# A change to a kernel

A Trainium2 kernel in raw Bass. Each change is traced through the code before it is run; then its result is given, and at the end why.

## The inputs

From the reference program:

~~~python
D_MODEL = 1024
BATCH = 1
SEQ = 1024
DEPTH = 2
N_META = 16
HEAD_DIM = 64
RWKV_HEADS = 8
RWKV_WIDTH = RWKV_HEADS * HEAD_DIM
DECAY_LORA = 64
ICLR_LORA = 64
GATE_LORA = 160
GN_EPS = 64e-5
MLA_HEADS = 8
QK_NOPE_DIM = 64
QK_ROPE_DIM = 32
V_HEAD_DIM = 64
Q_LORA_RANK = 256
KV_LORA_RANK = 256
ROPE_THETA = 10000.0
ATTN_BLOCK = 128
MLA_WIDTH = MLA_HEADS * V_HEAD_DIM
D_FF = 2816
CONV_WIDTH = 3
N_BRANCHES = 2
RWKV_COLS = 3 * RWKV_WIDTH + DECAY_LORA + ICLR_LORA + GATE_LORA
MLA_COLS = Q_LORA_RANK + KV_LORA_RANK + QK_ROPE_DIM
GATE_COLS = N_BRANCHES * D_MODEL
IN_COLS = RWKV_COLS + MLA_COLS + GATE_COLS
DEEPNORM_ALPHA = float((2 * DEPTH) ** 0.25)
DEEPNORM_BETA = float((8 * DEPTH) ** -0.25)
LN_EPS = 1e-5
RMS_EPS = 1e-6
kernel_name = "hybrid_rwkv7_mla_convffn_deepnorm"
~~~

The reference program's inputs, by name, type and shape:

~~~text
x: float32 [1, 1024, 1024]
meta_tokens: float32 [16, 1024]
ln_in_g: float32 [1024]
ln_in_b: float32 [1024]
w_in: float32 [2, 1024, 4416]
mu_shift: float32 [2, 1824]
w0: float32 [2, 512]
w_lora_up: float32 [2, 64, 512]
a0: float32 [2, 512]
a_lora_up: float32 [2, 64, 512]
g_lora_up: float32 [2, 160, 512]
k_k: float32 [2, 512]
k_a: float32 [2, 512]
r_k: float32 [2, 8, 64]
lnx_g: float32 [2, 512]
lnx_b: float32 [2, 512]
q_norm_g: float32 [2, 256]
w_uq: float32 [2, 256, 768]
kv_norm_g: float32 [2, 256]
w_uk: float32 [2, 256, 512]
w_uv: float32 [2, 256, 512]
w_proj_rwkv: float32 [2, 512, 1024]
w_proj_mla: float32 [2, 512, 1024]
w_out: float32 [2, 1024, 1024]
ln1_g: float32 [2, 1024]
ln1_b: float32 [2, 1024]
w_up: float32 [2, 1024, 5632]
conv_w: float32 [2, 3, 5632]
conv_b: float32 [2, 5632]
w_down: float32 [2, 2816, 1024]
ln2_g: float32 [2, 1024]
ln2_b: float32 [2, 1024]
~~~

## The kernel

This version passes the check below. Parts that the changes do not touch are left out, as marked.

~~~python
import itertools
import math
from contextlib import ExitStack
import concourse.bass as bass
from concourse import mybir
F32 = mybir.dt.float32
F32R = mybir.dt.float32r
ACT = mybir.ActivationFunctionType
ALU = mybir.AluOpType
AX = mybir.AxisListType
P = 128
DM = 1024
# ... lines 13 to 16 left out
KD = DM // P
# ... lines 18 to 38 left out
FF = 2816
FT = FF // P
TD = T // 2
TQ = TD // 2
KF = FT // 2
MF = KD // 2
ORDER = (1, 3, 5, 6, 7, 4, 2)
RING = 14
NU = len(ORDER) * MF
# ... lines 48 to 57 left out
    def __init__(self, sem, credit=0, step=1):
        self.sem, self.credit, self.step = sem, credit, step
    def of(self, n):
        return n * self.step + self.credit * self.step
# ... lines 62 to 65 left out
        self.sem, self.names, self.per, self.at = sem, list(names), len(names), 0
# ... lines 67 to 73 left out
    def of(self, i, name, back=0):
        value = i * self.per + (1 - back) * self.per + self.names.index(name) + 1
        assert not isinstance(value, int) or value > 0, (i, name, back)
        return value
class Phase:
# ... lines 79 to 82 left out
    def __enter__(self):
        self.stack = ExitStack()
        self.sems = [self.stack.enter_context(self.nc.semaphore(n, num=self.FIRST + i)) for i, n in enumerate(self.names)]
# ... lines 86 to 94 left out
def build(nc, a, out):
    ds = bass.ds
# ... lines 97 to 104 left out
    def after(name, shape, dt=F32):
# ... lines 106 to 121 left out
    consts = after("consts", [P, 5])
# ... lines 123 to 186 left out
    def split_unit(pool, u, s, loads, loaded, hi_done, split, free, width=1024):
        pool.wait_ge(loaded[s].sem, loaded[s].of(loads))
        pool.wait_ge(*free)
        nc.gpsimd.tensor_tensor(w_hi[s][:, 0:width], w_raw[s][:, 0:width], consts[:, 4:5].broadcast_to([P, width]), ALU.mult).then_inc(hi_done.sem, 1)
        pool.wait_ge(hi_done.sem, hi_done.of(u + 1))
        nc.gpsimd.tensor_tensor(w_lo[s][:, 0:width], w_raw[s][:, 0:width], w_hi[s][:, 0:width],
                                ALU.subtract).then_inc(split.sem, 1)
    def split_next(pool, u, hi_done, lo_done, width=1024):
        nc.gpsimd.tensor_tensor(w_hi[u][:, 0:width], w_raw[u][:, 0:width], consts[:, 4:5].broadcast_to([P, width]), ALU.mult).then_inc(hi_done, 1)
        pool.wait_ge(hi_done, u + 1)
        nc.gpsimd.tensor_tensor(w_lo[u][:, 0:width], w_raw[u][:, 0:width], w_hi[u][:, 0:width], ALU.subtract).then_inc(lo_done, 1)
# ... lines 198 to 201 left out
    def kview(kt, w=P):
        return lambda raw: raw[:, 0:kt * w].rearrange("p (k n) -> p k n", k=kt)
# ... lines 204 to 255 left out
    with Phase(nc, "const_loaded", "inv_loaded", "act_steps", "dve_steps", "pool_steps", "pe_tr", "pe_rows", "rows_loaded", "first0_in", "first1_in", "ident_in", "first_up", "diag_zero", "diag_in",
# ... lines 257 to 261 left out
        acts, dves, pools = Steps(act_s, act_names), Steps(dve_s, dve_names), Steps(pool_s, pool_names)
        rows_n = [0]
        @block.sync
        def _(sp):
# ... lines 266 to 268 left out
            for i in range(1, NC):
                sp.dma_start(tok[:, i, :], a["x"][0, i * CH - META:(i + 1) * CH - META, :]).then_inc(tok_loaded[i], 16)
                if i == 5:
                    for u in range(2):
                        sp.dma_start(kview(KD)(w_raw[u]), first_unit(0, u)).then_inc(first_in[u], 16)
            sp.wait_ge(dves.sem, dves.of(0, f"zero{DEPTH - 1}"))
            for n in range(DEPTH):
# ... lines 276 to 291 left out
                sp.dma_start(kview(KD)(w_raw[n]), first_unit(0, 2 + n)).then_inc(first_in[n], 16)
# ... lines 293 to 468 left out
    def layer(l):
# ... lines 470 to 489 left out
        tiles = [("qn", 0), ("qn", 1), ("qn", 2), ("qn", 3), ("ra", 0), ("rb", 0), ("ra", 1), ("rb", 1),
# ... lines 491 to 503 left out
        with Phase(nc, "raw0_loaded", "raw1_loaded", "hi_done", "split", "used", "act_steps", "dve_steps", "pe_tile",
# ... lines 505 to 515 left out
            def _(sp):
# ... lines 517 to 521 left out
                sp.dma_start(corner[full, rest], a["c_causal"][0:1, CH - n:CH].broadcast_to([CH, n])).then_inc(corner_in, 16)
# ... lines 523 to 575 left out
            def _(pool):
                for n in range(2):
                    nc.gpsimd.tensor_tensor(w_hi[n][:, :], w_raw[1 - n][:, :], consts[:, 4:5].broadcast_to([P, 1024]), ALU.mult).then_inc(hi_done, 1)
                    pool.wait_ge(hi_done, n + 1)
                    nc.gpsimd.tensor_tensor(w_lo[n][:, :], w_raw[1 - n][:, :], w_hi[n][:, :], ALU.subtract).then_inc(split, 1)
# ... lines 581 to 628 left out
            def _(act):
# ... lines 630 to 656 left out
                for c in range(0, NC, 2):
                    act.wait_ge(up_tile, len(tiles) + c + 1)
# ... lines 659 to 662 left out
            def _(dve):
# ... lines 664 to 692 left out
                for c in range(1, NC, 2):
                    dve.wait_ge(up_tile, len(tiles) + c + 1)
# ... lines 695 to 746 left out
        with Phase(nc, "pe_steps", "act_steps", "dve_steps", "qk00_in", "qk01_in", "qk10_in", "qk11_in", "v00_in", "v01_in", "v10_in", "v11_in", "y0_stored", "pads",
# ... lines 748 to 760 left out
            def _(sp):
# ... lines 762 to 780 left out
                for u in range(2):
                    sp.dma_start(kview(KD)(w_raw[u]), w_in_v[:, :, 3 * RW + u * P:3 * RW + (u + 1) * P]).then_inc(next_in, 16)
# ... lines 783 to 971 left out
        with Phase(nc, "raw0_loaded", "raw1_loaded", "hi_done", "split", "used", "act_pre", "dve_pre",
# ... lines 973 to 982 left out
            def _(sp):
# ... lines 984 to 995 left out
                for s in range(2):
                    sp.wait_ge(split.sem, split.of(nt + s + 1))
                    sp.dma_start(kview(KD)(w_raw[s]), w_in_v[:, :, GATE0 + s * P:GATE0 + (s + 1) * P]).then_inc(first_in[s], 16)
# ... lines 999 to 1001 left out
            def _(pool):
                used.give(pool)
                pool.sem_inc(hi_done.sem, 2)
                with pool.Fori(0, nt // 2) as i:
                    for s in range(2):
                        split_unit(pool, i * 2 + (2 + s), s, i + 1, loaded, hi_done, split, (used.sem, used.of(i * 2 + (1 + s))))
# ... lines 1008 to 1123 left out
        with Phase(nc, "raw0_loaded", "raw1_loaded", "pe_steps", "act_steps", "dve_steps",
# ... lines 1125 to 1135 left out
            def _(sp):
                def weights(u):
                    if u >= 3:
                        sp.wait_ge(dves.sem, dves.of(0, f"lo{u - 2}"))
                    sp.dma_start(kview(KD)(w_raw[u % 2]), w_in_v[:, :, GATE0 + u * P:GATE0 + (u + 1) * P]).then_inc(raw_in[u % 2].sem, 16)
# ... lines 1141 to 1439 left out
        with Phase(nc, "pe_steps", "act_steps", "dve_steps", "chunk0_in", "chunk1_in", "chunk2_in", "inv0_in", "inv1_in", "zeros") as (block, sm):
# ... lines 1441 to 1615 left out
            def _(dve):
# ... lines 1617 to 1657 left out
                def state_update(c):
# ... lines 1659 to 1663 left out
                    for e in range(2):
                        rows, cols = slice(e * HD, (e + 1) * HD), slice(e * HD, (e + 1) * HD)
                        mine(f"h{c}a{e}")
                        dves.did(tt(st_bd[rows, :, cols], st_bd[rows, :, cols], decay[rows, :, c:c + 1].broadcast_to([HD, RT, HD]), ALU.mult), f"h{c}b{e}")
# ... lines 1668 to 1727 left out
        early_hi = place("early_hi", [P, 1024], F32R, low_at + (4 * TP + 31) // 32 * 32 + 32)
        early_lo = place("early_lo", [P, 1024], F32R, low_pair_at)
        early_raw = place("early_raw", [P, 1024], F32, low_pair_at)
# ... lines 1731 to 1733 left out
        cv = {(x_, i): cv_last if (x_, i) == ("v", 1) else after(f"cv_{x_}{i}", [P, TP]) for i in range(2) for x_ in "gv"}
        lsq_end = cursor[0]
        PAIR = 4 * TD
        dw_bytes = 4 * KF * P
# ... lines 1738 to 1742 left out
        def down_slot(name, at):
            return (place(f"{name}_hi", [P, KF * P], F32R, at), place(f"{name}_lo", [P, KF * P], F32R, at + dw_bytes),
                    place(f"{name}_raw", [P, KF * P], F32, at + dw_bytes))
        wsum = [place(f"wsum{i}", [P, 4, MF * P], F32, base + 8192 * i) for i in range(2)]
# ... lines 1747 to 1751 left out
        xq = place("xq", [P, KF, TD], F32, 16512)
        zq = place("zq", [P, KF, TD], F32, 16512 + KF * PAIR)
        ring_c, raws_c = pieces("ring_c", 5, 16512 + 2 * KF * PAIR)
        assert 16512 + 2 * KF * PAIR + 10 * PAIR <= w_at
        yq = place("yq", [P, KF, TD], F32, TOP)
        ring_d, _ = pieces("ring_d", 2, TOP + KF * PAIR)
        assert TOP + KF * PAIR + 4 * PAIR <= 229344
        ring_e, _ = pieces("ring_e", 1, low_at + (4 * TP + 31) // 32 * 32 + 32)
        ring = ring_a + ring_b + ring_c + ring_d + ring_e
        assert len(ring) == RING
        slots = [slot_c, down_slot("slot_a", w_at), down_slot("slot_b", w_at + 2 * dw_bytes)]
        assert w_at + 4 * dw_bytes <= w_end
        def ring_slot(x, k):
            return ring[(x * KF + k) % RING]
        lsq = [cv["g", 0], cv["v", 0]]
# ... lines 1767 to 1807 left out
        def shifted_act(act, n):
# ... lines 1809 to 1811 left out
            for k in range(KD):
# ... lines 1813 to 1815 left out
                elif k == KD - 1:
# ... lines 1817 to 1832 left out
        def deviate(dve, n, j):
            if j == 0:
                dve.wait_ge(n.act.sem, n.act.of(0, f"cc{NB - 1}"))
            n.dve.did(nc.vector.tensor_tensor(acc[:, j, :], acc[:, j, :], c_mean[:, :], ALU.subtract), f"d{j}")
# ... lines 1837 to 1841 left out
        def shifted_dve(dve, n):
            stt = nc.vector.scalar_tensor_tensor
            def corrected(k):
                n.dve.did(nc.vector.tensor_tensor(acc[:, k, :], d_last[:, :] if k == KD - 1 else acc[:, k, :], delta[:, :], ALU.subtract), f"s{k}")
# ... lines 1846 to 1848 left out
            n.dve.did(nc.vector.tensor_tensor(d_last[:, :], acc[:, KD - 1, :], c_mean[:, :], ALU.subtract), f"d{KD - 1}")
            dve.wait_ge(n.pe.sem, n.pe.of(0, "mean"))
            n.dve.did(stt(chunks3(delta[:, :]), n.mean_bank, 1.0 / DM, chunks3(c_mean[:, :]), ALU.mult, ALU.subtract), "delta")
# ... lines 1852 to 1856 left out
            n.dve.did(stt(chunks3(lrs[:, :]), n.var_bank, 1.0 / DM, chunks3(dd[:, :]), ALU.mult, ALU.subtract), "v")
# ... lines 1858 to 1861 left out
            for k in range(KD):
# ... lines 1863 to 1867 left out
                n.dve.did(stt(h_lo[:, k, :], acc[:, k, :], vecs[:, n.b_col + k:n.b_col + k + 1], h_hi[:, k, :], ALU.add, ALU.subtract), f"lo{k}")
# ... lines 1869 to 1954 left out
        def norm_dve(dve, n, other=None):
# ... lines 1956 to 1967 left out
            for k in range(KD):
# ... lines 1969 to 1971 left out
                n.dve.did(stt(h_lo[:, k, :], acc[:, k, :], vecs[:, n.b_col + k:n.b_col + k + 1], h_hi[:, k, :], ALU.add, ALU.subtract), f"lo{k}")
        pe_n = [f"{x_}{p}" for p in range(FT) for x_ in "gv"]
        act_n, dve_n = [], []
        for p in range(FT):
            act_n += [f"rg{p}", f"cg{p}"] + ([f"s{p}"] if p == FT - 1 else []) + [f"rv{p}", f"cv{p}"] + ([f"s{p}"] if p < FT - 1 else [])
# ... lines 1977 to 1979 left out
        down_units = [(x, i, j) for x, i in enumerate(ORDER) for j in range(MF)]
        pdn_n, ddn_n = [], []
        for x, i, j in down_units:
            pdn_n += [f"x{i}_{k}" for k in range(KF)] if j == MF - 1 else [f"d{i}_{j}"]
            ddn_n += [f"d{i}_{j}_{q}" for q in range(len(TARGETS[i]))]
        piece_n = [f"{i}_{k}" for i in ORDER for k in range(KF)]
        sum_n = [f"{i}_{k}" for i in ORDER if i in (5, 6, 7, 4) for k in range(KF)]
        def done_name(i, j):
            return f"x{i}_{KF - 1}" if j == MF - 1 else f"d{i}_{j}"
        def taken_name(i, j):
            return f"d{i}_{j}_{len(TARGETS[i]) - 1}"
        def down_bank(u):
            return (6, 0, 2, 4)[u % 4]
        with Phase(nc, "m_raw0_loaded", "m_raw1_loaded", "m_hi_done", "m_split", "m_used", "o_steps", "n1_pe", "n1_act", "n1_dve",
# ... lines 1994 to 1996 left out
                   "f0_out", "f1_out", "wsum0_in", "wsum1_in", "wsum0_out", "wsum1_out", "wsum_steps", "slot0_in", "slot1_in", "slot2_in", "slot_hi", "slot_lo",
                   "piece_hi", "piece_sum", "piece_lo", "ring0_in", "ring1_in", "ring2_in", "ring3_in", "xa_in", "xb_in", "ya_in", "yb_in", "za_in", "zb_in", "early_in", "early_split") as (block, sm):
            m_loaded, m_hi_done, m_split, m_used = stream(sm[0:5])
# ... lines 2000 to 2007 left out
            pdn, ddn = Steps(sm[27], pdn_n), Steps(sm[28], ddn_n)
            f_out, wsum_in, wsum_out = sm[45:47], sm[47:49], sm[49:51]
            sums = Steps(sm[51], [f"{n}{k}" for k in range(KF) for n in ("s1_", "s3_", "s2_", "s4_")])
            slot_in, slot_hi, slot_lo = sm[52:55], Steps(sm[55], [f"w{u}" for u in range(NU)]), Steps(sm[56], [f"w{u}" for u in range(NU)])
            p_hi, p_sum, p_lo = Steps(sm[57], piece_n), Steps(sm[58], sum_n), Steps(sm[59], piece_n)
            ring_in, x_q_in, y_q_in, z_q_in = sm[60:64], sm[64:66], sm[66:68], sm[68:70]
# ... lines 2014 to 2019 left out
            m0s, m1s = Steps(sm[38], ["x", "z0", "z1"]), Steps(sm[39], ["m0", "z0", "lo0", "m1", "z1", "lo1"])
            m_rounded, next_up, first_sum, turned, stored = sm[40:45]
            HALF = KD // 2
            w_rw_v = a["w_proj_rwkv"][l].rearrange("(k p) n -> p k n", p=P)
            w_ml_v = a["w_proj_mla"][l].rearrange("(k p) n -> p k n", p=P)
            w_out_v = a["w_out"][l].rearrange("(k p) n -> p k n", p=P)
            w_up_v = a["w_up"][l].rearrange("(k p) n -> p k n", p=P)
            early_in, early_split = sm[70:72]
            EARLY = 2
            w_dn = a["w_down"][l]
            w_dn_v = w_dn.rearrange("(k p) n -> p k n", p=P)
            UNITS = 2 * FT
            CUTS = ((0, 5), (5, KF))
# ... lines 2033 to 2035 left out
            def turn(u):
                return u - (u > EARLY)
            def unit_at(r):
                return r + (r >= EARLY)
            def up_source(u):
                col = (u % 2) * FF + (u // 2) * P
                return w_up_v[:, :, col:col + P]
            def down_source(i, j):
# ... lines 2044 to 2046 left out
                return w_dn_v[:, kb * KF:(kb + 1) * KF, mb * MF * P + j * P:mb * MF * P + (j + 1) * P]
            def quarter(lo, hi, kb, c):
                return f_d[kb * KF + lo:kb * KF + hi, :, c * TD:(c + 1) * TD].rearrange("k p t -> p k t")
            def piece_source(i, x, k):
                return {1: lambda: ring_slot(x, k)[2], 5: lambda: xq[:, k, :], 6: lambda: xq[:, k, :], 7: lambda: yq[:, k, :],
                        3: lambda: zq[:, k, :], 4: lambda: xq[:, k, :], 2: lambda: zq[:, k, :]}[i]()
            def part(k):
                return 0 if k < CUTS[0][1] else 1
            @block.sync
            def _(sp):
                m_split.give(sp)
# ... lines 2058 to 2061 left out
                def unit(u, s, kt, src):
                    load_unit(sp, u, s, m_loaded, m_split, [(kview(kt), src)])
                for s in range(2):
                    unit(s, s, RT, w_rw_v[:, :, s * P:(s + 1) * P])
# ... lines 2066 to 2071 left out
                with sp.Fori(0, HALF - 1) as i:
                    for s in range(2):
                        unit(i * 2 + (2 + s), s, RT, w_rw_v[:, :, ds(i * (2 * P) + (2 + s) * P, P)])
                    sp.wait_ge(m0s.sem, m0s.of(i, "x"))
                    sp.dma_start(mt[:, :], ymla_d[i + 1]).then_inc(x_in, 16)
                    for s in range(2):
                        gate_row(i + 1, s, 0, (m0s.sem, m0s.of(i, f"z{s}")))
                for s in range(2):
                    unit(KD + s, s, RT, w_ml_v[:, :, s * P:(s + 1) * P])
                for s in range(2):
                    gate_row(0, s, 1, (m0s.sem, m0s.of(HALF - 1, f"z{s}")))
                with sp.Fori(0, HALF - 1) as i:
# ... lines 2084 to 2095 stand in the diff
                    load_unit(sp, max(turn(u), 3) if u >= 2 else u, u % 2, loaded, split, [(kview(KD), up_source(u))])
                def wsum_load(k):
                    b = k % 2
                    if k < 2:
                        sp.wait_ge(m_used.sem, m_used.of(3 * KD))
                    else:
                        sp.wait_ge(wsum_out[b], 16 * (k // 2))
                    for q, (kb, mb) in enumerate(((0, 1), (0, 0), (1, 1), (1, 0))):
                        sp.dma_start(wsum[b][:, q, :], w_dn[(kb * KF + k) * P:(kb * KF + k + 1) * P, mb * MF * P:(mb + 1) * MF * P]).then_inc(wsum_in[b], 16)
# ... lines 2105 to 2108 left out
                def wsums_stored():
                    for b in range(2):
                        sp.wait_ge(wsum_out[b], 16 * ((KF + 1 - b) // 2))
                def f_store(p):
                    sp.wait_ge(dves.sem, dves.of(0, f"f{p}"))
                    sp.dma_start(f_d[p], cv["v", p % 2][:, 0:T]).then_inc(f_out[p % 2], 16)
                def down_unit(u):
                    x, i, j = down_units[u]
                    if u == 0:
                        wsums_stored()
                    elif u == 1:
                        sp.wait_ge(split.sem, split.of(UNITS - 1))
                        sp.wait_ge(pes.sem, pes.of(0, f"g{FT - 1}"))
                    elif u == 2:
                        sp.wait_ge(pes.sem, pes.of(0, f"v{FT - 1}"))
                    else:
                        sp.wait_ge(pdn.sem, pdn.of(0, done_name(*down_units[u - 3][1:])))
# ... lines 2126 to 2131 left out
                for p in range(FT):
# ... lines 2133 to 2135 left out
                    if p >= 2:
                        f_store(p - 2)
                    if 2 <= p < KF + 2:
                        wsum_store(p - 2)
                        if p < KF:
                            wsum_load(p)
                down_unit(0)
                sp.wait_ge(f_out[0], 16 * 6)
                sp.wait_ge(f_out[1], 16 * 5)
                sp.dma_start(raws_a[:, :, :], quarter(0, 5, 0, 0)).then_inc(ring_in[0], 16)
                sp.dma_start(raws_b[:, :, :], quarter(5, 6, 0, 0)).then_inc(ring_in[1], 16)
                f_store(FT - 2)
                down_unit(1)
                sp.wait_ge(pes.sem, pes.of(0, f"v{FT - 1}"))
                sp.dma_start(raws_c[:, 0:2, :], quarter(6, 8, 0, 0)).then_inc(ring_in[2], 16)
                sp.dma_start(raws_c[:, 2:5, :], quarter(8, KF, 0, 0)).then_inc(ring_in[3], 16)
# ... lines 2152 to 2164 stand in the diff
                    if u == 4:
                        for n, (lo, hi) in enumerate(CUTS):
                            sp.dma_start(yq[:, lo:hi, :], quarter(lo, hi, 0, 1)).then_inc(y_q_in[n], 16)
                    if down_units[u][1:] == (7, 1):
                        for n, (lo, hi) in enumerate(CUTS):
                            sp.wait_ge(p_sum.sem, p_sum.of(0, f"7_{hi - 1}"))
                            sp.dma_start(zq[:, lo:hi, :], quarter(lo, hi, 1, 0)).then_inc(z_q_in[n], 16)
                if l + 1 < DEPTH:
                    sp.wait_ge(pdn.sem, pdn.of(0, done_name(2, 1)))
                    for s in range(2):
                        sp.dma_start(kview(KD)(w_raw[s]), first_unit(l + 1, s)).then_inc(next_in[s], 16)
                    for s in range(2):
                        sp.wait_ge(next_lo, s + 1)
                        sp.dma_start(kview(KD)(w_raw[s]), first_unit(l + 1, 2 + s)).then_inc(next_in[s], 16)
# ... lines 2179 to 2191 left out
            def _(pool):
                def weight_sums(k):
# ... lines 2194 to 2197 left out
                    pool.wait_ge(sums.sem, sums.of(0, f"s1_{k}"))
                    sums.did(nc.gpsimd.tensor_tensor(a21, a11, a21, ALU.subtract), f"s3_{k}")
                    pool.wait_ge(sums.sem, sums.of(0, f"s3_{k}"))
                    sums.did(nc.gpsimd.tensor_tensor(a11, a22, a11, ALU.subtract), f"s2_{k}")
                    pool.wait_ge(sums.sem, sums.of(0, f"s2_{k}"))
                    sums.did(nc.gpsimd.tensor_tensor(a12, a12, a11, ALU.subtract), f"s4_{k}")
                m_used.give(pool)
                for s in range(2):
                    split_unit(pool, s, s, 1, m_loaded, m_hi_done, m_split, (m_used.sem, m_used.of(s - 1)), RT * P)
# ... lines 2207 to 2221 stand in the diff
                        pool.wait_ge(n1.dve.sem, n1.dve.of(0, f"d{KD - 1}"))
                    split_unit(pool, r, u % 2, u // 2 + 1 - (u % 2 == 0 and u > EARLY), loaded, hi_done, split,
                               (pes.sem, pes.of(0, pe_n[u - 2 if u != EARLY + 2 else u - 4])) if r >= 2 else (m_used.sem, m_used.of(3 * KD - 1 + u)))
                    if u % 2 and 1 <= u // 2 <= KF:
                        weight_sums(u // 2 - 1)
                for u in range(NU):
                    hi, lo, raw = slots[u % 3]
                    pool.wait_ge(slot_hi.sem, slot_hi.of(0, f"w{u}"))
                    slot_lo.did(nc.gpsimd.tensor_tensor(lo[:, :], raw[:, :], hi[:, :], ALU.subtract), f"w{u}")
                if l + 1 < DEPTH:
                    for s in range(2):
                        pool.wait_ge(next_hi, s + 1)
                        nc.gpsimd.tensor_tensor(w_lo[s][:, :], w_raw[s][:, :], w_hi[s][:, :], ALU.subtract).then_inc(next_lo, 1)
                    pool.wait_ge(next_in[0], 16 * 2)
                    pool.wait_ge(pdn.sem, pdn.of(0, done_name(*down_units[-1][1:])))
                    nc.gpsimd.tensor_tensor(w_hi3[2][:, :], w_raw[0][:, :], consts[:, 4:5].broadcast_to([P, 1024]), ALU.mult).then_inc(next_hi, 1)
                    pool.wait_ge(next_hi, 3)
                    nc.gpsimd.tensor_tensor(w_lo3[2][:, :], w_raw[0][:, :], w_hi3[2][:, :], ALU.subtract).then_inc(next_lo, 1)
            @block.tensor
            def _(pe):
                def up_products(p):
# ... lines 2243 to 2246 left out
                        return
                    for s, x_ in enumerate("gv"):
                        u = 2 * p + s
                        if u == EARLY:
                            pe.wait_ge(early_split, 2)
                            w_h, w_l_ = early_hi, early_lo
                        else:
                            pe.wait_ge(split.sem, split.of(turn(u) + 1))
# ... lines 2255 to 2272 stand in the diff
                        for q, (w, t) in enumerate(((w_h, hi), (w_h, lo), (w_l_, hi))):
                            for c in range(2):
                                last = nc.tensor.matmul(psum[:, b + c, 0:TQ], w[:, k * P:(k + 1) * P], t[:, c * TQ:(c + 1) * TQ],
# ... lines 2276 to 2282 stand in the diff
                def high_ready(k):
                    pe.wait_ge(n1.act.sem, n1.act.of(0, f"hi{k}"))
                def low_ready(k):
                    pe.wait_ge(n1.dve.sem, n1.dve.of(0, f"lo{k}"))
                def mean(j):
                    if j >= 2:
                        pe.wait_ge(gd.sem, gd.of(0, f"c{j - 1}"))
                    gp.did(product32(pset[min(j, 1)], [(head_ones[:, :], y[:, j, :])]), f"M{j}")
# ... lines 2291 to 2306 left out
                for j in range(RT):
                    if j == 0:
                        pe.wait_ge(gd.sem, gd.of(0, f"c{RT - 1}"))
                    elif j == 1:
# ... lines 2311 to 2318 left out
                def merged(u, s, kt, x_hi_, x_lo_, free, ready=None):
                    pe.wait_ge(m_split.sem, m_split.of(u + 1))
                    pe.wait_ge(*free)
                    product(pset[1 - s], kt, wtile(w_hi[s], kt), wtile(w_lo[s], kt), hk(x_hi_), hk(x_lo_), ready).then_inc(m_used.sem, 1)
                def y_ready(k):
                    pe.wait_ge(gd.sem, gd.of(0, f"lo{k}"))
                def m_ready(k):
                    pe.wait_ge(m1s.sem, m1s.of(k // 2, f"lo{k % 2}"))
# ... lines 2327 to 2330 left out
                with pe.Fori(0, HALF - 1) as i:
# ... lines 2332 to 2334 left out
                for s in range(2):
                    merged(KD + s, s, RT, x_hi, x_lo, (m0s.sem, m0s.of(HALF - 1, f"z{s}")), x_ready if s == 0 else None)
                with pe.Fori(0, HALF - 1) as i:
                    for s in range(2):
                        merged(i * 2 + (KD + 2 + s), s, RT, x_hi, x_lo, (m1s.sem, m1s.of(i, f"m{s}")))
                for s in range(2):
                    merged(2 * KD + s, s, KD, m_hi, m_lo, (m1s.sem, m1s.of(HALF - 1, f"m{s}")), m_ready if s == 0 else None)
# ... lines 2342 to 2350 left out
                for i in range(HALF - 2):
                    for s in range(2):
                        merged(i * 2 + (2 * KD + 2 + s), s, KD, m_hi, m_lo, (outs.sem, outs.of(i, f"r{s}")), shift_inside if i * 2 + 2 + s == SHIFT + 1 else None)
                def mean_inside(k):
                    if k == KD - 3:
                        pe.wait_ge(outs.sem, outs.of(HALF - 1, "t0"))
                        mean_of_first(n1)
                for s in range(2):
                    merged(3 * KD - 2 + s, s, KD, m_hi, m_lo, (outs.sem, outs.of(HALF - 2, f"r{s}")), mean_inside if s else None)
                pe.wait_ge(outs.sem, outs.of(HALF - 1, "r1"))
# ... lines 2361 to 2367 stand in the diff
                mean_of_first(n2)
                pe.wait_ge(ddn.sem, ddn.of(0, taken_name(*down_units[-1][1:])))
                norm_pe(pe, n2)
                if l + 1 < DEPTH:
                    pe.wait_ge(next_lo, 2)
                    two_products(w_hi, w_lo, lambda k: pe.wait_ge(n2.act.sem, n2.act.of(0, f"hi{k}")), lambda k: pe.wait_ge(n2.dve.sem, n2.dve.of(0, f"lo{k}")), lambda last, s: last.then_inc(next_up, 1))
                    pe.wait_ge(next_up, 2)
                else:
                    out_pe(pe, n2, turned)
            @block.scalar
            def _(act):
# ... lines 2379 to 2403 left out
                with act.Fori(0, HALF) as i:
                    act.wait_ge(x_in, i * 16 + 16)
                    nc.scalar.activation(x_hi[:, ds(i, 1), :].rearrange("p o t -> p (o t)"), mt[:, :], ACT.Copy).then_inc(x_rounded, 1)
                with act.Fori(0, HALF) as i:
                    for s in range(2):
                        act.wait_ge(m1s.sem, m1s.of(i, f"z{s}"))
                        nc.scalar.activation(m_hi[:, ds(i * 2 + s, 1), :].rearrange("p o t -> p (o t)"), mt[:, :], ACT.Copy).then_inc(m_rounded, 1)
# ... lines 2411 to 2420 left out
                def taken(p, x_):
# ... lines 2422 to 2426 left out
                    if p >= 2 and x_ == "v":
                        act.wait_ge(f_out[tile], 16 * (p // 2))
                    at = V_CW + col * FT + p
                    acts.did(nc.scalar.activation(chunks3(cv[x_, tile][:, :]), pset[col], ACT.Identity,
                                                  scale=vecs[:, at + 4 * FT:at + 4 * FT + 1], bias=vecs[:, at + 6 * FT:at + 6 * FT + 1]), f"c{x_}{p}")
                def gated(p):
                    act.wait_ge(dves.sem, dves.of(0, f"t0g{p}"))
                    acts.did(nc.scalar.activation(cv["g", p % 2][:, :], cv["g", p % 2][:, :], ACT.Silu), f"s{p}")
                def slot_high(u):
                    hi, lo, raw = slots[u % 3]
                    act.wait_ge(slot_in[u % 3], 16 * (u // 3 + 1))
                    slot_hi.did(nc.scalar.activation(hi[:, :], raw[:, :], ACT.Copy), f"w{u}")
                def piece_high(x, k):
                    i = ORDER[x]
# ... lines 2441 to 2446 stand in the diff
                        act.wait_ge(z_q_in[part(k)], 16)
                    elif i == 2:
                        act.wait_ge(z_q_in[part(k)], 32)
                    else:
                        act.wait_ge(p_sum.sem, p_sum.of(0, f"{i}_{k}"))
                    p_hi.did(nc.scalar.activation(ring_slot(x, k)[0], piece_source(i, x, k), ACT.Copy), f"{i}_{k}")
                for p in range(FT):
                    taken(p, "g")
                    if p == FT - 1:
# ... lines 2456 to 2463 left out
                    if p < FT - 1:
                        gated(p)
                for k in range(6, KF):
                    piece_high(0, k)
                slot_high(2)
                for u, (x, i, j) in enumerate(down_units):
                    if x + 1 < len(ORDER):
# ... lines 2471 to 2473 left out
                        if j == 3:
                            for k in range(3, KF):
                                piece_high(x + 1, k)
                    if 3 <= u + 2 < NU:
# ... lines 2478 to 2487 left out
            def _(dve):
                stt = nc.vector.scalar_tensor_tensor
                dves.give(dve)
                ddn.give(dve)
# ... lines 2492 to 2499 left out
                def low(j):
                    dve.wait_ge(ga.sem, ga.of(0, f"hi{j}"))
                    gd.did(nc.vector.tensor_tensor(y_lo[:, j, :], gt[j % 2][:, :], y_hi[:, j, :], ALU.subtract), f"lo{j}")
# ... lines 2503 to 2521 left out
                m1s.give(dve)
                one = lambda ap: ap.rearrange("p o t -> p (o t)")
                with dve.Fori(0, HALF) as i:
                    dve.wait_ge(x_rounded, i + 1)
                    m0s.did(nc.vector.tensor_tensor(one(x_lo[:, ds(i, 1), :]), mt[:, :], one(x_hi[:, ds(i, 1), :]), ALU.subtract), "x")
                    for s in range(2):
                        dve.wait_ge(m_used.sem, m_used.of(i * 2 + (s + 1)))
                        dve.wait_ge(gate_in[s], i * 16 + 16)
                        m0s.did(nc.vector.tensor_tensor(chunks3(one(z[:, ds(i * 2 + s, 1), :])), pset[1 - s], chunks3(gbuf[s][:, :]), ALU.mult), f"z{s}")
                with dve.Fori(0, HALF) as i:
                    for s in range(2):
                        t = ds(i * 2 + s, 1)
                        dve.wait_ge(m_used.sem, m_used.of(i * 2 + (KD + s + 1)))
                        dve.wait_ge(gate_in[s], i * 16 + 16 * (HALF + 1))
                        dve.wait_ge(m1s.sem, m1s.of(i, "lo0") if s else m1s.of(i, "lo1", 1))
                        m1s.did(nc.vector.tensor_tensor(chunks3(mt[:, :]), pset[1 - s], chunks3(gbuf[s][:, :]), ALU.mult), f"m{s}")
                        dve.wait_ge(m1s.sem, m1s.of(i, f"m{s}"))
                        m1s.did(nc.vector.tensor_tensor(mt[:, :], mt[:, :], one(z[:, t, :]), ALU.add), f"z{s}")
                        dve.wait_ge(m_rounded, i * 2 + (s + 1))
                        m1s.did(nc.vector.tensor_tensor(one(m_lo[:, t, :]), mt[:, :], one(m_hi[:, t, :]), ALU.subtract), f"lo{s}")
# ... lines 2542 to 2547 left out
                for k in range(KD):
                    i, s = k // 2, k % 2
                    dve.wait_ge(m_used.sem, m_used.of(2 * KD + k + 1))
# ... lines 2551 to 2567 left out
                dve.wait_ge(outs.sem, outs.of(HALF - 1, "r1"))
# ... lines 2569 to 2572 left out
                def conv(p, x_):
                    c, t, at = cv[x_, p % 2], up[x_, p % 2], V_CW + "gv".index(x_) * FT + p
                    dve.wait_ge(acts.sem, acts.of(0, f"c{x_}{p}"))
                    dves.did(stt(c[:, :], t[:, 1:TP + 1], vecs[:, at + 2 * FT:at + 2 * FT + 1], c[:, :], ALU.mult, ALU.add), f"t1{x_}{p}")
                    dve.wait_ge(dves.sem, dves.of(0, f"t1{x_}{p}"))
                    dves.did(stt(c[:, :], t[:, 0:TP], vecs[:, at:at + 1], c[:, :], ALU.mult, ALU.add), f"t0{x_}{p}")
                def product_of(p):
                    v, g = cv["v", p % 2], cv["g", p % 2]
# ... lines 2581 to 2583 left out
                def piece_low(x, k):
# ... lines 2585 to 2587 left out
                    p_lo.did(nc.vector.tensor_tensor(lo, piece_source(i, x, k), hi, ALU.subtract), f"{i}_{k}")
                def piece_sum(i, k):
                    src = {5: yq, 6: zq, 7: zq, 4: zq}[i]
# ... lines 2591 to 2594 left out
                    elif i == 6:
                        dve.wait_ge(p_lo.sem, p_lo.of(0, f"5_{k}"))
                    elif i == 4:
                        dve.wait_ge(z_q_in[part(k)], 32)
                        dve.wait_ge(p_lo.sem, p_lo.of(0, f"6_{k}"))
                    p_sum.did(nc.vector.tensor_tensor(dst[:, k, :], src[:, k, :], dst[:, k, :], ALU.subtract), f"{i}_{k}")
                def down_taken(u):
                    x, i, j = down_units[u]
                    dve.wait_ge(pdn.sem, pdn.of(0, done_name(i, j)))
                    if x:
                        dve.wait_ge(ddn.sem, ddn.of(0, taken_name(ORDER[x - 1], j)))
                    b = down_bank(u)
                    for q, (first, c) in enumerate(TARGETS[i]):
                        t = acc[:, j + MF * first, c * TD:(c + 1) * TD].rearrange("p (b n) -> p b n", b=2)
                        ddn.did(nc.vector.tensor_tensor(t, t, psum[:, b:b + 2, 0:TQ], ALU.add), f"d{i}_{j}_{q}")
# ... lines 2610 to 2613 left out
                for p in range(FT):
                    conv(p, "g")
                    if p == FT - 1:
                        for k in range(6):
                            piece_low(0, k)
                    if p < FT - 1:
                        conv(p, "v")
                        product_of(p)
                for k in range(6, KF):
                    piece_low(0, k)
                conv(FT - 1, "v")
                product_of(FT - 1)
                n2.dve.give(dve)
                dve.wait_ge(n1.act.sem, n1.act.of(0, f"acc{KD - 1}"))
                for u, (x, i, j) in enumerate(down_units):
                    if u:
                        down_taken(u - 1)
                    if x + 1 < len(ORDER):
                        nxt = ORDER[x + 1]
                        if nxt in (5, 6, 7, 4) and j in (1, 2):
                            for k in (range(6) if j == 1 else range(6, KF)):
# ... lines 2635 to 2638 left out
                        if j == 3:
                            for k in range(3, KF):
                                piece_low(x + 1, k)
                    elif j == 0:
                        dve.wait_ge(ddn.sem, ddn.of(0, taken_name(4, MF - 1)))
                        for m in range(1, MF):
                            summed(m)
                    else:
                        dve.wait_ge(ddn.sem, ddn.of(0, taken_name(2, j - 1)))
                        summed(MF + j - 1)
                down_taken(NU - 1)
# ... lines 2650 to 2699 left out
~~~

## The check

Each version is built for the chip and then run in the instruction-level simulator with its race detector on. The run must end, and the outputs must be finite and agree with the reference within bounds. A version can fail by a data race, a semaphore race, a deadlock, NaN or inf, wrong values, a read of memory that it has not written, or a refusal by the build. The simulator fills memory that was never written with NaN and refuses most reads of bytes that still belong to an earlier tile.

## Change 1, to the kernel above

~~~diff
--- before.py
+++ after.py
@@ -2084,12 +2084,12 @@
                     for s in range(2):
                         unit(i * 2 + (KD + 2 + s), s, RT, w_ml_v[:, :, ds(i * (2 * P) + (2 + s) * P, P)])
                         gate_row(i + 1, s, 1, (m1s.sem, m1s.of(i, f"m{s}")))
-                with sp.Fori(0, HALF) as i:
-                    for s in range(2):
-                        unit(i * 2 + (2 * KD + s), s, KD, w_out_v[:, :, ds(i * (2 * P) + s * P, P)])
+                for m in range(KD):
+                    unit(2 * KD + m, m % 2, KD, w_out_v[:, :, m * P:(m + 1) * P])
+                    if m == 2:
+                        sp.wait_ge(m1s.sem, m1s.of(HALF - 1, "lo1"))
+                        sp.dma_start(kview(KD)(early_raw), up_source(EARLY)).then_inc(early_in, 16)
                 split.give(sp)
-                sp.wait_ge(m1s.sem, m1s.of(HALF - 1, "lo1"))
-                sp.dma_start(kview(KD)(early_raw), up_source(EARLY)).then_inc(early_in, 16)
                 def up_unit(u):
                     if u < 2:
                         sp.wait_ge(m_split.sem, m_split.of(3 * KD - 1 + u))
@@ -2152,13 +2152,14 @@
                 down_unit(2)
                 for n, (lo, hi) in enumerate(CUTS[:1]):
                     sp.dma_start(zq[:, lo:hi, :], quarter(lo, hi, 1, 1)).then_inc(z_q_in[n], 16)
-                f_store(FT - 1)
-                for b in range(2):
-                    sp.wait_ge(f_out[b], 16 * (FT // 2))
-                for n, (lo, hi) in enumerate(CUTS[1:]):
-                    sp.dma_start(zq[:, lo:hi, :], quarter(lo, hi, 1, 1)).then_inc(z_q_in[1 + n], 16)
                 for u in range(3, NU):
                     down_unit(u)
+                    if u == 3:
+                        f_store(FT - 1)
+                        for b in range(2):
+                            sp.wait_ge(f_out[b], 16 * (FT // 2))
+                        for n, (lo, hi) in enumerate(CUTS[1:]):
+                            sp.dma_start(zq[:, lo:hi, :], quarter(lo, hi, 1, 1)).then_inc(z_q_in[1 + n], 16)
                     if u == 3:
                         for n, (lo, hi) in enumerate(CUTS):
                             sp.dma_start(xq[:, lo:hi, :], quarter(lo, hi, 0, 0)).then_inc(x_q_in[n], 16)
@@ -2207,15 +2208,15 @@
                 with pool.Fori(0, KD - 1) as i:
                     for s in range(2):
                         split_unit(pool, i * 2 + (2 + s), s, i + 2, m_loaded, m_hi_done, m_split, (m_used.sem, m_used.of(i * 2 + (1 + s))), RT * P)
-                with pool.Fori(0, HALF) as i:
-                    for s in range(2):
-                        split_unit(pool, i * 2 + (2 * KD + s), s, i + (KD + 1), m_loaded, m_hi_done, m_split, (m_used.sem, m_used.of(i * 2 + (2 * KD - 1 + s))))
+                for m in range(KD):
+                    split_unit(pool, 2 * KD + m, m % 2, m // 2 + (KD + 1), m_loaded, m_hi_done, m_split, (m_used.sem, m_used.of(2 * KD - 1 + m)))
+                    if m == 2:
+                        pool.wait_ge(early_in, 16)
+                        nc.gpsimd.tensor_tensor(early_hi[:, :], early_raw[:, :], consts[:, 4:5].broadcast_to([P, 1024]), ALU.mult).then_inc(early_split, 1)
+                        pool.wait_ge(early_split, 1)
+                        nc.gpsimd.tensor_tensor(early_lo[:, :], early_raw[:, :], early_hi[:, :], ALU.subtract).then_inc(early_split, 1)
                 sums.give(pool)
                 slot_lo.give(pool)
-                pool.wait_ge(early_in, 16)
-                nc.gpsimd.tensor_tensor(early_hi[:, :], early_raw[:, :], consts[:, 4:5].broadcast_to([P, 1024]), ALU.mult).then_inc(early_split, 1)
-                pool.wait_ge(early_split, 1)
-                nc.gpsimd.tensor_tensor(early_lo[:, :], early_raw[:, :], early_hi[:, :], ALU.subtract).then_inc(early_split, 1)
                 for r in range(UNITS - 1):
                     u = unit_at(r)
                     if u == 1:
@@ -2255,18 +2256,19 @@
                             w_h, w_l_ = w_hi[u % 2], w_lo[u % 2]
                         pe.wait_ge(acts.sem, acts.of(0, f"c{x_}{p - 1}"))
                         pes.did(product(pset[s], KD, wtile(w_h, KD), wtile(w_l_, KD), hk(h_hi), hk(h_lo)), f"{x_}{p}")
-                def down_product(u):
+                def down_product(u, tiles=range(KF)):
                     x, i, j = down_units[u]
                     w_h, w_l_, _ = slots[u % 3]
                     b = down_bank(u)
-                    pe.wait_ge(slot_lo.sem, slot_lo.of(0, f"w{u}"))
-                    if u == 1:
-                        pe.wait_ge(acts.sem, acts.of(0, f"cg{FT - 1}"))
-                    elif u in (2, 3):
-                        pe.wait_ge(acts.sem, acts.of(0, f"cv{FT - 1}"))
-                    elif u >= 4:
-                        pe.wait_ge(ddn.sem, ddn.of(0, taken_name(*down_units[u - 4][1:])))
-                    for k in range(KF):
+                    if tiles[0] == 0:
+                        pe.wait_ge(slot_lo.sem, slot_lo.of(0, f"w{u}"))
+                        if u == 1:
+                            pe.wait_ge(acts.sem, acts.of(0, f"cg{FT - 1}"))
+                        elif u in (2, 3):
+                            pe.wait_ge(acts.sem, acts.of(0, f"cv{FT - 1}"))
+                        elif u >= 4:
+                            pe.wait_ge(ddn.sem, ddn.of(0, taken_name(*down_units[u - 4][1:])))
+                    for k in tiles:
                         if j == 0:
                             pe.wait_ge(p_lo.sem, p_lo.of(0, f"{i}_{k}"))
                         hi, lo, _ = ring_slot(x, k)
@@ -2276,7 +2278,7 @@
                                                         start=(k == 0 and q == 0), stop=(k == KF - 1 and q == 2))
                         if j == MF - 1:
                             pdn.did(last, f"x{i}_{k}")
-                    if j < MF - 1:
+                    if j < MF - 1 and tiles[-1] == KF - 1:
                         pdn.did(last, f"d{i}_{j}")
                 pes.give(pe)
                 pdn.give(pe)
@@ -2361,7 +2363,10 @@
                 shifted_pe(pe, n1)
                 for p in range(FT):
                     up_products(p)
-                for u in range(NU):
+                for tiles in (range(6), range(6, KF)):
+                    for u in range(2):
+                        down_product(u, tiles)
+                for u in range(2, NU):
                     down_product(u)
                 n2.pe.give(pe)
                 pe.wait_ge(n2.dve.sem, n2.dve.of(0, f"t{KD - 2}"))
@@ -2441,6 +2446,9 @@
                     n = x * KF + k
                     if n >= RING:
                         act.wait_ge(pdn.sem, pdn.of(0, f"x{ORDER[(n - RING) // KF]}_{(n - RING) % KF}"))
+                    if KF <= n < RING:
+                        act.wait_ge(dves.sem, dves.of(0, f"f{FT - 1}"))
+                        act.wait_ge(f_out[(FT - 1) % 2], 16 * (FT // 2))
                     if i == 1:
                         act.wait_ge(ring_in[0 if k < 5 else 1 if k < 6 else 2 if k < 8 else 3], 16)
                     elif i == 3:
~~~

### Trace

1. The hunks, in order.
 - SP, out-projection loads: the `Fori` over HALF becomes `for m in range(KD)`. The `early_raw` load (`early_in`) moves from after the last unit to after m=2.
 - SP, down phase: `f_store(FT - 1)`, the two `f_out` waits and the second cut of `zq` (`z_q_in[1]`) move behind `down_unit(3)`.
 - Pool: the unit splits are unrolled. The early split (`early_hi`, `early_lo`, `early_split`) moves after m=2, ahead of `sums.give` and `slot_lo.give`.
 - PE: `down_product` takes a tile range. Units 0 and 1 run as tiles 0..5 of each, then 6..10 of each (PSUM banks 6,7 and 0,1).
 - ScalarE: `piece_high` gains waits on `f{FT-1}` and `f_out[1]` for n in 11..13.

2. Do the unrolled units keep their counts? KD=8, HALF=4. The old unit number was `i*2 + 2*KD + s`, and the new one is `2*KD + m` with m=2i+s. Loads: m=0 gives 9, m=3 gives 10, m=7 gives 12, equal to `i + (KD+1)`. The free wait is `m_used.of(15+m)`: m=0 gives 15, m=7 gives 22, equal to the old form. Columns `m*P` run 0..896, as before. `split_unit` uses `hi_done.of(u+1)` with u from 16 to 23. Every number matches.

3. Can SP and Pool block each other at m=2? SP has issued unit 18, then waits `m1s.of(HALF - 1, "lo1")`. That DVE step needs `m_used.of(16)`, the last gate rows and `m_rounded`. Merge units 0..15 and all gate rows come earlier in SP's program, and their splits come earlier in Pool's. Pool waits `early_in` only after splitting unit 18, which needs `m_used.of(17)`. The PE reaches that on units split earlier. SP's wait depends on nothing behind `early_in`, so there is no cycle.

4. Are the early buffers free that soon? Formerly Pool wrote `early_hi` after the split of unit 23, so after `m_used.of(22)`. Now 17 products suffice, plus `lo1`. `m_hi` and `m_lo` are read by products 16..23. The old write could already overlap product 23, which reads every k of both, so in a race-free base the early buffers lie off them. `x_hi`, `x_lo`, `z`, `mt` and `gbuf` are finished: `m1s` "m1" of the last trip waits for product 15, and `lo1` follows the last read of `mt` and `z`. `early_raw` keeps its explicit wait, though the queue position no longer adds that of unit 23's load. The `low_at` layout and the scratch of the first `outs` steps are in omitted lines, so a conflict with them cannot be shown.

5. Inside the early split, `early_lo` shares its address with `early_raw`. The multiply reads raw and writes hi, `early_split` reaches 1, and the subtraction then works element by element in place, as before. The PE waits `early_split` 2 before unit 2. The gives of `sums` and `slot_lo` still precede Pool's own uses of those semaphores. The operands are all SBUF, legal for GpSimd.

6. PE interleave. KF=11, MF=4. First call: u=0, tiles 0..5, waits `slot_lo` w0, and each k waits `p_lo` `1_k`. Second: u=1, tiles 0..5, waits w1 and `cg21`. It has j=1 and so no `p_lo` wait, but the PE has just passed those waits in unit 0. Third: unit 0, tiles 6..10, with their `p_lo` waits. Fourth: unit 1, tiles 6..10, covered by the third.

7. Do the open groups disturb each other? Unit 0 accumulates in banks 6 and 7, unit 1 in 0 and 1. The Trainium skill's PSUM page makes the clearing of the written bits a matter of one bank and its quadrants, so a start in bank 0 leaves bank 6 alone. `start` occurs only at k=0, q=0 for each c, and `stop` at k=10. Bank 0's earlier reader is covered by `cg21`, taken at `tiles[0] == 0`.

8. Step names: `pdn.did(last, f"d{i}_{j}")` fires only where `tiles[-1] == 10`, in the order d1_0, d1_1, d1_2, then x1_0.., the order of `pdn_n`. No early signal exists for either first half. The second halves skip slot waits that the first halves satisfied. Slot 0 is reloaded by `down_unit(3)` only after d1_0, which now fires after unit 0's tile 10.

9. Does the new order hang? Tiles 6..10 need `raws_c`, loaded after `v21`, before `down_unit(2)`. ScalarE's `piece_high(0, 6..)` and DVE's `piece_low(0, 6..)` precede anything dependent on d1_0. Unit 1's first half needs slot 1, loaded by `down_unit(1)` after `g21`, ahead of `raws_c` in SP's queue. The lines that call `slot_high(0)` and `slot_high(1)` are omitted. `slot_high(2)` follows them before the unit loop, so their work belongs before it. The chain closes without a cycle.

10. SP move. `down_unit(3)` waits d1_0, then loads slot 0. Could that load overwrite `cv["v", 1]`, now stored later? Slot 0 was already filled by `down_unit(0)` while `cv["v", 1]` for p=21 was yet to be computed, so the two do not overlap. The `xq` (u=3) and `yq` (u=4) loads still come after the `f_out` waits. The second cut of `zq` comes after both `f_out` values reach 176, so row 21 of `f_d` has landed before it is read.

11. What else did the old position order? `slot_high(3)` used to wait for a load issued after the f store finished, which shielded ScalarE's later writes. Piece x=1, k=0..2 goes to ring slots 11, 12 and 13, in `ring_d` and `ring_e`, and waits only `z_q_in[0]`, issued before the f store. Could it overwrite the source? The new lines for `KF <= n < RING` wait `dves` f21 and `f_out[1]` at 16*11. Odd p from 1 to 21 makes 11 stores, so 176 is the full count. The DMA page of the Trainium skill takes the full count as all data landed.

12. From n=14 the slots are 0, 1, ... again, which held x=0 pieces while conv(21) ran, and each write waits its `x1_k`. `piece_low` follows `p_hi`, so the lo halves inherit the guard. Slot 13 covers `early_hi`, whose only reader, up unit 2, ended long before.

13. Can ScalarE's new wait hang? f21 needs `cv21`, issued by ScalarE before the unit loop. The store needs SP past `down_unit(3)`, hence d1_0, hence x=0 pieces and slots 0 and 1, all earlier on ScalarE. `slot_high(3)` is not needed for it. This closes even if the pieces sit in the very first unit's iteration. `z_q_in[1]`, wanted by pieces k>=5, is issued without waiting for those pieces.

14. Python names: the `for tiles in` loop makes `tiles` local to the PE function. The printed uses of the outer list are in another phase, so none breaks. SP's `m` touches no printed closure.

15. Forecast: every moved wait is either retained or replaced, so a pass is expected. The riskiest new access is ScalarE's write to ring slots 11..13 beside the late store of `cv["v", 1]`, closed by `act.wait_ge(f_out[(FT - 1) % 2], 16 * (FT // 2))`. The remaining doubt is a race on the earlier `early_raw`/`early_hi` writes through omitted placements.

Verdict before the run: it passes the check (chance of passing: 85 in 100).

### Result

The version passed the check. It also gave the right result on a Trainium2 chip.

## Why change 1 passed

A near version failed with a data race:

~~~text
RaceCondition: Single-core race (core 0)
WRITE(ring_d_hi_10135) without proper synchronization with prior op READ(cv_g1_10117) which is DVE instruction #1121, but this WRITE is only synchronized with DVE instructions through #1118.
Prior Instruction I-18885 : DVE TensorTensor wait:S[dve_steps]>=219 out=[dt.float32@cv_last_10107_set:[[1044, 128], [1, 1044]]] in=[dt.float32@cv_last_10107_set:[[1044, 128], [1, 1044]], dt.float32@cv_g1_10117_set:[[1044, 128], [1, 1044]]] op=AluOpType.mult  update:S[dve_steps]++1
[cut]
~~~

From that version to this one:

~~~diff
--- before.py
+++ after.py
@@ -2447,4 +2447,7 @@
                     if n >= RING:
                         act.wait_ge(pdn.sem, pdn.of(0, f"x{ORDER[(n - RING) // KF]}_{(n - RING) % KF}"))
+                    if KF <= n < RING:
+                        act.wait_ge(dves.sem, dves.of(0, f"f{FT - 1}"))
+                        act.wait_ge(f_out[(FT - 1) % 2], 16 * (FT // 2))
                     if i == 1:
                         act.wait_ge(ring_in[0 if k < 5 else 1 if k < 6 else 2 if k < 8 else 3], 16)
~~~

The delicate place is ScalarE's write of pieces n = 11, 12 and 13 into ring slots 11 to 13. Slots 11 and 12 are `ring_d`. Before the change, SP issued `down_unit(3)` only after `f_store(FT - 1)` and both `f_out` waits, so ScalarE's wait on that load in `slot_high(3)` also ordered its later writes behind the last product, f21.

Now `down_unit(3)` comes first and needs only `d1_0`. The near version's message names the result: the write of `ring_d_hi` against DVE instruction #1121, a multiply that reads `cv_g1` and `cv_last`. That is likely `product_of(FT - 1)`. The ordering reached only #1118, likely `piece_low(0, 10)`: `d1_0` follows it, while the two steps of `conv(FT - 1, "v")` and the product come after it.

The only difference is the `KF <= n < RING` block. `act.wait_ge(dves.sem, dves.of(0, f"f{FT - 1}"))` orders the write after the product. The `f_out[1]` wait at 176 adds the end of the last store. The rule comes from the message and code: a wait that stood behind another wait in a queue loses that order when the queue is rearranged. A variant with only one of the two waits was not run.

The trace in hindsight. The forecast was right. Step 11 decided it: it saw that the moved load had shielded ScalarE's writes and quoted the added waits. One detail is false, without effect on the verdict: step 12 calls up unit 2 the only reader of `early_hi`, but Pool's subtraction into `early_lo` reads it too, before that unit.

Step 15 named the store of `cv["v", 1]` and the `f_out` line; the message names DVE's read of `cv_g1`, for which the `f21` wait suffices.

Steps 4, 9 and 13 leaned on omitted placements and ScalarE calls. The pass settles for the checker the early buffers and the absence of a hang; the correct chip run agrees in its result but does not prove every order.

To carry over. When a store and its waits move behind a load in one queue, list each engine that waits on that load and what it writes next into reused bytes, and check for a wait that covers the last reader of those bytes, direct or inherited through another wait.
